# A change to a kernel

A Trainium2 kernel in raw Bass. Each change is traced through the code before it is run; then its result is given, and at the end why.

## The inputs

From the reference program:

~~~python
D_MODEL = 1024
BATCH = 1
SEQ = 512
DEPTH = 1
N_MIXERS = 2
N_HYENA_LAYERS = (DEPTH + N_MIXERS - 1) // N_MIXERS
N_NA_LAYERS = DEPTH // N_MIXERS
GRID_W = 64
RMS_EPS = 1e-6
HY_SHORT_CONV = 3
HY_EMB_DIM = 33
HY_N_BANDS = (HY_EMB_DIM - 1) // 2
HY_FILTER_WIDTH = 64
HY_FAST_DECAY_PCT = 0.3
HY_SLOW_DECAY_PCT = 1.5
HY_DECAY_TARGET = 1e-2
NA_HEADS = 16
NA_HEAD_DIM = D_MODEL // NA_HEADS
NA_KH = 8
NA_KW = 16
FFN_HIDDEN = -(-8 * D_MODEL // (3 * 256)) * 256
DEPTH_2 = 2
CHUNK = 64
N_MEM = 256
A_GROUPS = 4
A_GROUP_DIM = 128
A_WIDTH = A_GROUPS * A_GROUP_DIM
A_BLOCK = 128
FOX_HEADS = 8
FOX_HEAD_DIM = 64
FOX_WIDTH = FOX_HEADS * FOX_HEAD_DIM
Q_BLOCK = 128
POOL_WINDOWS = (2, 4, 8, 16)
POOL_GROUP_DIM = 128
POOL_WIDTH = len(POOL_WINDOWS) * POOL_GROUP_DIM
CONV_WIDTH = 512
CONV_K = 3
MIX_WIDTH = 1024
EVEN_IN = 2 * A_WIDTH + 3 * FOX_WIDTH + FOX_HEADS
ODD_IN = POOL_WIDTH + 3 * CONV_WIDTH
XA_HEADS = 4
XA_HEAD_DIM = 128
XA_WIDTH = XA_HEADS * XA_HEAD_DIM
def setup_inputs(seed=0):
    out = dict(first_inputs(seed))
    for name, value in second_inputs(seed + 1).items():
        if name != "x":
            out[name + "_2"] = value
    return out
def setup_inputs(seed=0):
    import zlib
    import numpy as np
    out = dict(_drawn_inputs(seed))
    spreads = {}
    factors = {'norm_ffn': 2.74,
     'hy_f_b1': 8.0,
     'hy_f_b2': 8.0,
     'hy_f_b3': 8.0,
     'hy_f_freq': 8.0,
     'g_xa_2': 8.0,
     'g_mem_2': 5.503,
     'xa_gq_2': 8.0,
     'xa_gk_2': 8.0,
     'e_g_qn_2': 6.017,
     'e_g_kn_2': 5.236,
     'o_s_pool_2': 2.932}
    for name, (base, spread) in spreads.items():
        noise = np.random.default_rng([zlib.crc32(name.encode()), seed]).standard_normal(out[name].shape)
        drawn = base * np.exp(spread * noise) if base else spread * noise
        out[name] = __import__('jax').numpy.asarray(drawn.astype(out[name].dtype))
    for name, factor in factors.items():
        out[name] = (out[name] * factor).astype(out[name].dtype)
    return out
~~~

## The kernel

This version passes the check below. Parts that the changes do not touch are left out, as marked.

~~~python
import math
from contextlib import ExitStack, contextmanager
import numpy as np
import concourse.bass as bass
from concourse import mybir
P = 128
T = 512
D = 1024
KT = D // P
TT = T // P
FF = -(-(8 * D) // (3 * 256)) * 256
FT = FF // P
# ... lines 13 to 18 left out
HEADS, HD = 8, 64
XH, XD = 4, 128
# ... lines 21 to 69 left out
TAPS_AFTER = {2: (0, 0), 3: (0, 1), 4: (0, 2), 5: (0, 3), 7: (1, 0), 8: (1, 1), 9: (1, 2), 10: (1, 3)}
PAIRS = HEADS // 2
# ... lines 72 to 74 left out
        for qt in range(TT):
# ... lines 76 to 83 left out
def fox_vector_steps():
    order, waiting = [], []
    def scores(p, qt):
# ... lines 87 to 89 left out
    for qt in range(TT):
        scores(0, qt)
    for p in range(PAIRS):
        for qt in range(TT):
# ... lines 94 to 99 left out
            elif waiting:
                order.append(waiting.pop())
# ... lines 102 to 104 left out
FOX_PE, FOX_DVE = fox_steps(), fox_vector_steps()
# ... lines 106 to 115 left out
def counted_loop(eng, trips, counts):
# ... lines 117 to 121 left out
    for c, per in counts.items():
        assert c.n - start[c] == per, (c.sem, c.n - start[c], per)
        c.i, c.n = None, c.n + per * (trips - 1)
def build(nc, ins, out):
# ... lines 126 to 155 left out
    a_hi = at("a_hi", [P, KT, T], F32R)
    a_lo = at("a_lo", [P, KT, T], F32R)
# ... lines 158 to 164 left out
    decay_r = at("decay_r", [104, T], F32R, offset=sumsq_at)
# ... lines 166 to 168 left out
    def c(name, n, lo=0):
        return ca[:, CA[name] + lo:CA[name] + lo + n]
    def par(name, k=0, rows=P):
        return param[0:rows, COL[name] + k:COL[name] + k + 1]
# ... lines 173 to 236 left out
    k_hi = late("k_hi", [P, 4, T], F32R)
    k_lo = late("k_lo", [P, 4, T], F32R)
    q_hi = put("q_hi", [P, 4, T], F32R)
    q_lo = put("q_lo", [P, 4, T], F32R)
    v_at = pos[0]
    values = put("values", [P, TT, T])
    late, _ = area(v_at)
    q_raw = late("q_raw", [P, TT, T])
    sel_r = put("sel_r", [104, HEADS], F32R)
    ident_r = put("ident_r", [P, P], F32R)
# ... lines 247 to 249 left out
    mask_r, mask_0 = masks[:, 0:2 * P], masks[:, P:3 * P]
# ... lines 251 to 257 left out
    k_raw = late("k_raw", [P, TT, T])
# ... lines 259 to 264 left out
    def turned(p, qt, j=None):
# ... lines 266 to 303 left out
    acc = ctx.enter_context(nc.psum_tensor("acc", [P, 4, 512], F32))
    aux = ctx.enter_context(nc.psum_tensor("aux", [P, 4, 512], F32))
    def sem(name):
        return ctx.enter_context(nc.semaphore(name))
# ... lines 308 to 312 left out
    acc_ready = sem("acc_ready")
    acc_free = sem("acc_free")
    aux_ready = sem("aux_ready")
# ... lines 316 to 343 left out
    assert DOWN[-1][1] == FT
# ... lines 345 to 349 left out
    mark, acc_mark = {}, {}
    def small_inputs(eng):
# ... lines 352 to 359 left out
        for name in PARAM_64:
            eng.dma_start(row_b[r - P:r - P + 1, :].rearrange("a (two c) -> a two c", two=2),
                          ins[name].rearrange("a (two c) -> a two c", two=1).to_broadcast([1, 2, 64]))\
# ... lines 363 to 372 left out
            eng.dma_start(dst, ins[name][0]).then_inc(in_filter, 16)
    def half_inputs(eng, half):
        ch = slice(half * HALF, (half + 1) * HALF)
        for r in range(2):
            eng.dma_start(f_wout[64 * r:64 * (r + 1), :], ins["hy_f_wout"][0].rearrange("p (r c) -> p r c", r=2)[:, r, ch])\
                .then_inc(in_half[half], 16)
            eng.dma_start(decay[:, r, :], ins["hy_decay"][0, r:r + 1, ch].to_broadcast([P, HALF]))\
                .then_inc(in_half[half], 16)
    block = ctx.enter_context(nc.Block())
    @block.tensor
    def _(pe):
        lo_seen, acc_freed, aux_freed = Count(w_lo_ready), Count(acc_free), Count(aux_free)
        inputs, squares, scaled = Count(pe_input), Count(sq_ready), Count(probs_scaled)
        n_acc, n_aux, scores = [0], [0], [0]
        def block_done(outs):
# ... lines 388 to 393 stand in the diff
                pe.wait_ge(acc_free, acc_freed.next())
            n_acc[0] += 1
            return acc[:, (n_acc[0] - 1) % 4, :]
        def open_aux(name=None):
            if n_aux[0] >= 4:
                pe.wait_ge(aux_free, aux_freed.next())
            mark[name] = n_aux[0]
            n_aux[0] += 1
            return aux[:, (n_aux[0] - 1) % 4, :]
        def aux_result(name):
            pe.wait_ge(aux_free, mark[name] + 1)
        def operand(k=1):
            pe.wait_ge(pe_input, inputs.next(k))
        def second_half():
# ... lines 408 to 416 left out
        def exact(o, l_hi, l_lo, r_hi, r_lo, start, stop):
            nc.tensor.matmul(o, l_hi, r_hi, start=start, stop=False)
            nc.tensor.matmul(o, l_hi, r_lo, start=False, stop=False)
            return nc.tensor.matmul(o, l_lo, r_hi, start=False, stop=stop)
        def acc_result(name):
            pe.wait_ge(acc_free, acc_mark[name] + 1)
        def wide_block(r_hi, r_lo, kt=KT, outs=2, between=None, wait_from=KT, n=T, rows=P, name=None,
                       inside=None, each=None, low_from=KT, late_from=None):
            wh, wl = block_in(kt, rows * outs, whole=kt * rows * outs <= HALF_BLK)
            order = [(o, k) for o in range(outs) for k in range(kt)]
            if late_from is not None:
# ... lines 428 to 431 left out
            for o, k in order:
                if k == 0:
                    banks.append(open_acc((name, o)))
                if each and o == 0:
                    each(k)
                if k >= wait_from and o == 0:
                    operand()
                if k >= low_from and o == 0:
                    pe.wait_ge(c_lo_ready, k - low_from + 1)
                if inside and o == 1 and k == kt // 2:
                    inside()
                if o == 0 and k * rows * outs == HALF_BLK:
                    second_half()
                cs = slice(o * rows, (o + 1) * rows)
                last = exact(banks[o][0:rows, 0:n], wh[:, k, cs], wl[:, k, cs], r_hi[:, k, 0:n], r_lo[:, k, 0:n],
                             k == 0, k == kt - 1)
                if k == kt - 1:
                    last.then_inc(acc_ready, 1)
# ... lines 450 to 464 stand in the diff
                        ts = slice(t * P, (t + 1) * P)
# ... lines 466 to 475 stand in the diff
            operand()
            bank = open_aux("stats")
            nc.tensor.matmul(bank, ones_r[:, :], sum_hi[:, :], start=True, stop=False)
            nc.tensor.matmul(bank, ones_r[:, :], sum_lo[:, :], start=False, stop=True).then_inc(aux_ready, 1)
        def stats_columns(*sums):
            bank = open_aux("stats_columns")
            for j, s in enumerate(sums):
                for t in range(TT):
                    last = nc.tensor.matmul(bank[:, TT * j + t:TT * j + t + 1], s[:, t * P:(t + 1) * P], ones[:, 0:1],
                                            start=True, stop=True)
            last.then_inc(aux_ready, 1)
        def transposes(name, parts, in_acc=False):
            bank = open_acc(name) if in_acc else open_aux(name)
            for j, part in enumerate(parts):
                n = part.shape[0]
                last = nc.tensor.transpose(bank[:, j * P:j * P + n], part, ident[0:n, 0:n])
            last.then_inc(acc_ready if in_acc else aux_ready, 1)
        def plain(name, l, r, rows=P, n=T):
            bank = open_aux(name)
            nc.tensor.matmul(bank[0:rows, 0:n], l, r, start=True, stop=True).then_inc(aux_ready, 1)
        def out_projection(r_hi, r_lo, ready=0, after_first=None, low_from=KT):
            for j in range(4):
                wide_block(r_hi, r_lo, wait_from=ready if j == 0 else KT, low_from=low_from if j == 0 else KT,
                           late_from=min(ready, low_from) if j == 0 else None)
# ... lines 500 to 506 left out
        def layer(j):
            if j:
                pe.wait_ge(sine_ready, j)
            plain(("layer", j), (fw1, fw2, fw3)[j][:, :], hbuf[0:64, :] if j else feat[:, :], rows=P if j == 2 else 64)
        pe.wait_ge(in_ident, 16)
        pe.wait_ge(in_gain, 16)
        transposes("gain", [row_a[0:8, :]])
# ... lines 514 to 526 left out
        def taps(half, n):
# ... lines 528 to 531 left out
            banks = [open_aux(("taps", half, n, r)) for r in range(2)]
            if last_taps:
                open_aux("spare")
            for r in range(2):
                rows = slice(64 * r, 64 * (r + 1))
                nc.tensor.matmul(banks[r], h3[rows, n * P:(n + 1) * P], f_wout[rows, :], start=True, stop=True)\
                    .then_inc(aux_ready, 2 if last_taps and r else 1)
        def x_tile(k):
            if 0 < k < KT - 3:
                x_transposes(k + 3)
            aux_result(("x", k))
        def x_roots():
            operand()
            bank = open_aux("x roots")
            for t in range(TT):
                last = nc.tensor.matmul(bank[:, t * P:(t + 1) * P], small[:, 32 + t:33 + t].to_broadcast([P, P]), ident,
                                        start=True, stop=True)
            last.then_inc(aux_ready, 1)
        for b in range(12):
            between = {1: lambda: layer(1)}.get(b)
            each = x_tile if b == 0 else None
            if b - 1 in TAPS_AFTER:
                between = lambda b=b: taps(*TAPS_AFTER[b - 1])
            wide_block(a_hi, a_lo, between=between, each=each, inside=parameters if b == 0 else None)
# ... lines 556 to 559 left out
        def signal(half, in_acc):
            for t in range(TT):
                par, j = t // 2, t % 2
                transposes(("s", half, t), [s_t[:, 4 * half + ct, 256 * j:256 * (j + 1)]
                                            .rearrange("c (n two) -> c two n", two=2)[:, par, :] for ct in range(4)],
                           in_acc=in_acc)
        def tap_norms():
# ... lines 567 to 575 left out
            last.then_inc(aux_ready, 4)
        def forward(what, half, f, in_acc, middle=None):
            for par in range(2):
                if par and middle:
                    middle()
                for trig in range(2):
# ... lines 582 to 591 left out
                    last.then_inc(acc_ready if in_acc else aux_ready, 1)
        def inverse(half, in_acc):
            banks = [open_acc(("y", half, ct)) if in_acc else open_aux(("y", half, ct)) for ct in range(4)]
            for j in range(2):
                for odd, ready in enumerate((y_even_ready, y_odd_ready)):
                    pe.wait_ge(ready, 2 * half + j + 1)
                    ns = slice(256 * odd, 256 * (odd + 1))
                    for ct in range(4):
# ... lines 600 to 602 left out
                        if (j, odd) == (1, 1):
                            last.then_inc(acc_ready if in_acc else aux_ready, 1)
# ... lines 605 to 618 left out
        acc_result(("s", 1, TT - 1))
# ... lines 620 to 622 left out
        block_done(24)
# ... lines 624 to 630 left out
        block_done(4)
        operand(4)
        out_projection(c_hi, c_lo, ready=KT, low_from=4)
# ... lines 634 to 636 left out
        def swiglu(last=False):
            wide_block(a_hi, a_lo, inside=stats, wait_from=0, late_from=KT - 2)
            wide_block(a_hi, a_lo)
            with counted_loop(pe, FT // 2 - 1, {lo_seen: 4, acc_freed: 4}):
                for _ in range(2):
                    wide_block(a_hi, a_lo)
            block_outs.extend([2, 2] * (FT // 2 - 2))
            n_acc[0] += 4 * (FT // 2 - 2)
            h_in, first = [0], n_acc[0]
            for pair in range(4):
                banks = []
                for k0, k1 in DOWN:
                    wh, wl = block_in(k1 - k0, 256)
                    for o in range(2):
                        if k0 == 0:
                            banks.append(open_acc())
                        cs = slice(o * P, (o + 1) * P)
                        for k in range(k0, k1):
                            if h_in[0] == k:
                                operand()
# ... lines 657 to 663 left out
                        if k1 == FT:
                            mm.then_inc(acc_ready, 1)
                    if k1 != FT:
                        mm.then_inc(w_passed, 1)
                    block_done(2 if k1 == FT else 0)
# ... lines 669 to 674 left out
        def even_sums():
            pe.wait_ge(acc_free, n_acc[0] - 2)
            stats_columns(sumsq, tmp[4])
        def even_roots():
            operand()
            for first in (40, 44):
                bank = open_aux("roots")
                for t in range(TT):
                    last = nc.tensor.matmul(bank[:, t * P:(t + 1) * P], small[:, first + t:first + t + 1].to_broadcast([P, P]),
                                            ident, start=True, stop=True)
                last.then_inc(aux_ready, 1)
        def gmlp(g):
            bank = open_aux(("gmlp", g))
# ... lines 688 to 690 left out
            last.then_inc(aux_ready, 1)
        def gmlps():
            operand()
# ... lines 694 to 696 left out
                gmlp(g)
        wide_block(a_hi, a_lo, inside=even_sums, wait_from=0, late_from=KT - 2)
        wide_block(a_hi, a_lo, between=even_roots)
        pe.wait_ge(in_even, 16 * 4)
        transposes("w_sp", [w_sp[:, g, :] for g in range(4)])
        token_blocks(a_hi, a_lo, TT, name="g")
        wh, wl = block_in(KT, 8, whole=True)
        bank = open_acc("f")
        open_acc("f spare")
        for k in range(KT):
            last = exact(bank[0:8, :], wh[:, k, :], wl[:, k, :], a_hi[:, k, :], a_lo[:, k, :], k == 0, k == KT - 1)
        last.then_inc(acc_ready, 2)
        block_done(2)
        token_blocks(a_hi, a_lo, TT, name="q", inside=gmlps)
# ... lines 711 to 726 stand in the diff
                for kt in range(kts):
                    qs = slice(P if kt == kts - 1 else 0, 2 * P)
                    out_cs = slice(2 * P * i + qs.start, 2 * P * (i + 1))
                    for j in range(2):
                        cs = slice(P * p + HD * j, P * p + HD * (j + 1))
                        last = nc.tensor.matmul(bank[HD * j:HD * (j + 1), out_cs], values[:, kt, cs], pt[i][p % 2][:, j, kt, qs],
                                                start=kt == 0, stop=kt == kts - 1)
            last.then_inc(aux_ready, 1)
        def mixed_out(o, ks):
            wh, wl = mixed_w
            cs = slice(o * P, (o + 1) * P)
# ... lines 738 to 761 stand in the diff
                if qt < 2:
                    transposes(("T", p, qt, 0), tiles[0] + tiles[1])
                else:
                    for j in range(2):
                        transposes(("T", p, qt, j), tiles[j])
            elif what == "O":
                mixed_values(p)
            else:
                mixed_w = block_in(KT, 256)
                mixed_banks = [open_acc(("mixed", o)) for o in range(2)]
                mixed_out(0, range(4))
        second_half()
        for k in range(4, KT - 1):
            aux_result(("O", k - 4))
            mixed_out(0, (k,))
        mixed_out(1, range(4))
        mixed_values(PAIRS - 1)
        mixed_out(1, range(4, KT - 1))
        aux_result(("O", PAIRS - 1))
        for o in range(2):
            mixed_out(o, (KT - 1,)).then_inc(acc_ready, 1)
        block_done(2)
# ... lines 784 to 786 left out
        def cross(layer):
            def key_transposes():
                for m in range(2):
                    acc_result((("key", layer), m))
                    transposes(("key", layer, m), [k_tok[:, m, h * P:(h + 1) * P] for h in range(XH)])
            def query_columns(h):
# ... lines 793 to 798 left out
                if h % 2:
                    last.then_inc(aux_ready, 1 if h == 1 else 3)
            def before_second_query(k):
                if k == 2:
                    query_banks.append(open_aux("query_columns"))
# ... lines 804 to 808 left out
            def scores_of(h, parts=(0, 1)):
                acc_result((("query", layer, h // 2), h % 2))
                for j in parts:
                    bank = open_acc(("cross", layer, h, j))
                    scores[0] += 1
                    for e in range(2):
                        qs = slice((2 * j + e) * P, (2 * j + e + 1) * P)
                        last = exact(bank[:, e * M:(e + 1) * M], xq_hi[:, h, qs], xq_lo[:, h, qs],
                                     xk_hi[:, h, :], xk_lo[:, h, :], True, True)
                    last.then_inc(acc_ready, 1)
# ... lines 819 to 823 left out
            def mix(h):
                aux_result(("turned", layer, h, 1))
                if h == 0:
                    aux_result(("value", layer, 1))
                hs = slice(h * P, (h + 1) * P)
                bank = open_aux(("mixed", layer, h))
# ... lines 830 to 832 left out
                last.then_inc(aux_ready, 1)
            aux_result(("mem", layer, 3))
            token_blocks(m_hi, m_lo, 2, name=("key", layer))
            wide_block(a_hi, a_lo, wait_from=0, name=("query", layer, 0))
            key_transposes()
            query_banks = []
            wide_block(a_hi, a_lo, name=("query", layer, 1), each=before_second_query, inside=lambda: query_columns(1))
            aux_result(("key", layer, 1))
            query_banks.append(open_aux("query_columns"))
# ... lines 842 to 845 left out
            value_banks = [open_aux(("value", layer, m)) for m in range(2)]
            def values(b):
                wh, wl = block_in(4, 512)
                for m in range(2):
                    ms = slice(m * P, (m + 1) * P)
# ... lines 851 to 858 left out
            values(0).then_inc(w_passed, 1)
# ... lines 860 to 874 left out
            def crossed(k, outs):
                aux_result(("mixed", layer, k))
                for o in outs:
                    cs = slice(o * P, (o + 1) * P)
                    last = exact(banks[o], wh[:, k, cs], wl[:, k, cs], xo_hi[:, k, :], xo_lo[:, k, :], k == 0, k == 3)
                    if k == 3:
                        last.then_inc(acc_ready, 1)
# ... lines 882 to 894 left out
        wide_block(a_hi, a_lo, inside=stats, wait_from=0, late_from=KT - 2)
# ... lines 896 to 907 left out
        out_projection(yo_hi, yo_lo, ready=4, after_first=lambda: memory_transposes(1))
        cross(1)
        swiglu(last=True)
    @block.vector
    def _(dve):
        V = nc.vector
# ... lines 914 to 916 left out
        n_acc, n_aux = [0], [0]
# ... lines 918 to 936 left out
        def take_acc():
            settle()
            dve.wait_ge(acc_ready, acc_done.next())
            n_acc[0] += 1
            return acc[:, (n_acc[0] - 1) % 4, :]
        def free_acc(ins, again=False):
            signal_with(ins, acc_read)
            if again:
                settle()
        def take_aux():
            settle()
            dve.wait_ge(aux_ready, aux_done.next())
            n_aux[0] += 1
            return aux[:, (n_aux[0] - 1) % 4, :]
        def free_aux(ins, again=False):
            signal_with(ins, aux_read)
            if again:
                settle()
# ... lines 955 to 978 left out
        def halve(hi, lo, src, last=for_pe):
# ... lines 980 to 991 left out
        def add_square(k, sums, square, last=None):
# ... lines 993 to 1025 left out
        for k in range(KT):
# ... lines 1027 to 1030 left out
            bank, gain = take_aux(), par("norm_mix", k)
# ... lines 1032 to 1037 left out
        def layer_argument(j):
            rows = P if j == 2 else 64
# ... lines 1040 to 1131 left out
        def signal_sums(in_acc, last=for_act):
# ... lines 1133 to 1143 left out
        def products(half, f, in_acc):
# ... lines 1145 to 1147 left out
            for sign in range(2):
# ... lines 1149 to 1152 left out
                if (f, sign) == (0, 0):
                    dve.wait_ge(acc_ready, acc_mark[("G", half, 1, 3)] + 1)
# ... lines 1155 to 1174 left out
        dve.wait_ge(aux_free, mark["norms"] + 1)
# ... lines 1176 to 1192 left out
        signal_sums(True, last=step)
# ... lines 1194 to 1222 left out
        def final_residual():
# ... lines 1224 to 1226 left out
            for k in range(KT):
# ... lines 1228 to 1234 left out
                late.append((k, bank))
# ... lines 1236 to 1238 left out
            free_acc(V.tensor_tensor(sumsq[:, :], sumsq[:, :], bank, ALU.add), again=True)
        swiglu(final_residual)
        sums, s12, rcol, eps_of = small[:, 52:60], small[:, 48:52], small[:, 40:44], small[:, 76:80]
        free_aux(V.tensor_copy(sums, take_aux()[:, 0:8]), again=True)
# ... lines 1243 to 1249 left out
        free_aux(V.tensor_copy(rstd[:, :], take_aux()), again=True)
        for i in range(3):
            free_acc(V.tensor_tensor(tmp[i][:, :], take_acc(), rstd[:, :], ALU.mult))
        rms1 = take_aux()
        for k in range(KT):
            ins = V.scalar_tensor_tensor(x[:, k, :], x[:, k, :], par("norm_final", k), rms1, ALU.mult, ALU.mult)
        free_aux(ins)
        free_acc(V.tensor_tensor(tmp[3][:, :], take_acc(), rstd[:, :], ALU.mult))
        free_aux(V.tensor_copy(w_sp[:, :, :].rearrange("p g t -> p (g t)"), take_aux()), again=True)
# ... lines 1259 to 1265 left out
        for t in range(2):
            g_rows = g_tok[:, t, :].rearrange("p (g c) -> p g c", g=4)
            scale = row_small[:, 16 + 4 * t:20 + 4 * t].rearrange("p (g one) -> p g one", one=1).to_broadcast([P, 4, P])
            V.tensor_tensor(g_rows, g_rows, scale, ALU.mult).then_inc(g_scaled_first, 1)
        acc_read.next(TT)
        n_acc[0] += TT
        acc_done.next(TT)
        dve.wait_ge(acc_free, acc_read.value())
        take_acc()
        f_bank = acc[:, (n_acc[0] - 1) % 4, :]
        take_acc()
# ... lines 1277 to 1282 left out
        step(V.memset(decay_r[:, :].bitcast(F32), 0.0))
        def decays():
            acted()
            f1 = tmp[4][0:8, :]
            step(V.scalar_tensor_tensor(gate[:, :], gate[:, :], 0.0, gate_log[:, :], ALU.min, ALU.subtract))
            step(V.tensor_tensor_scan(f1, ones[0:8, 0:1].to_broadcast([8, T]), gate[:, :], 0.0, ALU.mult, ALU.add))
            step(V.tensor_scalar(decay_r[0:8, :], f1, -1.0, None, ALU.mult))
            for r in (32, 96):
                step(V.scalar_tensor_tensor(decay_r[r:r + 8, :], f1, -1.0, decay_r[0:8, :].bitcast(F32), ALU.mult, ALU.subtract))
            for_pe(V.tensor_scalar(decay_r[64:72, :], f1, -1.0, None, ALU.mult))
        def spatial_gate(g):
            bank = take_aux()
            step(V.scalar_tensor_tensor(bank.rearrange("p (n t) -> p n t", n=TT), bank.rearrange("p (n t) -> p n t", n=TT),
                                        par("e_g_v_2", g), bs_bc[:, g:g + 1, :].to_broadcast([P, TT, P]), ALU.mult, ALU.add))
            free_aux(V.tensor_tensor(u_t[:, g, :], bank, u_t[:, g, :], ALU.mult), again=True)
# ... lines 1298 to 1303 left out
        def normalized_heads(raw, first, end):
            scr = [row_small[:, 32 * i:32 * (i + 1)] for i in range(4)]
            row_sums, mult, half, square = scr
            for t in range(first, end):
                acted()
                step(V.tensor_reduce(row_sums[:, 8 * t:8 * t + 8], by_head(tmp[t][:, :]), axis=AX.X, op=ALU.add))
            cs = slice(8 * first, 8 * end)
            by_time = row_sums[:, cs].rearrange("p (t h) -> p t h", h=HEADS)
            step(V.scalar_tensor_tensor(by_time, by_time, 1.0 / HD,
                                        eps_of[:, first:end].rearrange("p (t one) -> p t one", one=1)
                                        .to_broadcast([P, end - first, HEADS]), ALU.mult, ALU.add))
            root(mult[:, cs], row_sums[:, cs], 1, (half[:, cs], square[:, cs]), psum=False, eps=0.0)
            n_acc[0] += end - first
            acc_done.next(end - first)
            dve.wait_ge(acc_free, acc_read.next(end - first))
            for t in range(first, end):
# ... lines 1320 to 1330 stand in the diff
        decays()
        spatial_low(0)
        spatial_low(1)
        spatial_gate(2)
        normalized_heads(q_raw, 0, 2)
        spatial_low(2)
        normalized_heads(q_raw, 2, 4)
        spatial_gate(3)
        spatial_low(3)
# ... lines 1340 to 1348 stand in the diff
            return aux[:, (n_aux[0] - 1) % 4, :]
        exp_done = {}
# ... lines 1351 to 1356 stand in the diff
                exp_done[p, qt] = acc_read.next(2)
                for_act(V.tensor_reduce(small[:, 8 + 2 * qt:10 + 2 * qt], acc[:, b:b + 2, 0:n], axis=AX.X, op=ALU.max,
                                        negate=True))
            elif what == "R":
                dve.wait_ge(acc_free, exp_done[p, qt])
                signal_with(V.reciprocal(small[:, 24 + 2 * qt:26 + 2 * qt], small[:, 16 + 2 * qt:18 + 2 * qt]), inverted)
            elif what == "T":
                for j in range(1 if qt < 2 else 2):
                    free_aux(V.tensor_copy(turned(p, qt, j), from_bank(next_aux(), qt)))
            else:
                bank = next_aux()
                acted()
                halve(ye_hi[:, 4 + p, :], ye_lo[:, 4 + p, :], bank, last=free_aux)
        def memory(layer):
            acted()
            step(V.tensor_scalar(small[:, 28:30], small[:, 22:24], EPS / D, EPS * EPS, ALU.mult, ALU.add))
            root(small[:, 20:22], small[:, 22:24], D, (small[:, 24:26], small[:, 26:28]), psum=False)
            for j in range(4):
                bank = take_aux()
                acted()
                for e in range(2):
                    k = 2 * j + e
                    ins = V.scalar_tensor_tensor(m_lo[:, k, :], bank[:, e * M:(e + 1) * M], par("g_mem_2", 8 * layer + k),
                                                 m_hi[:, k, :].bitcast(F32), ALU.mult, ALU.subtract)
                free_aux(ins)
        residual(lambda k: ("g_xa_2", k), after_second=lambda: memory(0))
        def heads(ap):
            return ap.rearrange("p (h c) -> p h c", h=XH)
        def cross(layer):
            key_gain, rk, rq = small[:, 1:2], small[:, 32:40], small[:, 96:112]
            step(V.scalar_tensor_tensor(key_gain, par("xa_gq_2", layer), XD ** -0.5, par("xa_gk_2", layer),
                                        ALU.mult, ALU.mult))
            banks = []
            for m in range(2):
                banks.append(take_acc())
                acted()
                step(V.tensor_reduce(small[:, 40 + 4 * m:44 + 4 * m], heads(tmp[m][:, :]), axis=AX.X, op=ALU.add))
# ... lines 1394 to 1396 left out
            for m in range(2):
                scale = small[:, 32 + 4 * m:36 + 4 * m].rearrange("p (h one) -> p h one", one=1).to_broadcast([P, XH, P])
                free_acc(V.tensor_tensor(heads(k_tok[:, m, :]), heads(banks[m]), scale, ALU.mult), again=True)
            def query_low(i):
                bank = take_acc()
                acted()
                free_acc(V.tensor_tensor(xq_lo[:, i, :], bank, xq_hi[:, i, :].bitcast(F32), ALU.subtract))
            for i in range(2):
                query_low(i)
            for m in range(2):
                bank = take_aux()
                acted()
                ms = slice(m * P, (m + 1) * P)
                free_aux(V.scalar_tensor_tensor(xk_lo[:, :, ms], heads(bank), key_gain, xk_hi[:, :, ms].bitcast(F32),
                                                ALU.mult, ALU.subtract))
            query_low(2)
            def columns(first):
                bank = take_aux()
                eps, cs = small[:, 72:76], slice(4 * first, 4 * first + 8)
# ... lines 1416 to 1419 left out
                step(V.scalar_tensor_tensor(by_head(half), by_head(bank[:, 0:8]), 0.5 / XD,
                                            eps.rearrange("p (one t) -> p one t", one=1).to_broadcast([P, 2, TT]),
# ... lines 1422 to 1424 left out
                for n_step in range(3):
                    step(V.tensor_tensor(t, half, y, ALU.mult))
                    step(V.tensor_tensor(t, t, y, ALU.mult))
                    ins = V.scalar_tensor_tensor(y, t, 1.5, y, ALU.subtract, ALU.mult)
                    (free_aux if n_step == 2 else step)(ins)
                settle()
            exp_done = {}
            def scores_of(h, parts=(0, 1)):
                for j in parts:
                    i = (2 * h + j) % 4
                    bank = take_acc()
# ... lines 1436 to 1560 left out
    def _(act):
        S = nc.scalar
        evac, results, steps, inputs = Count(acc_free), Count(act_result), Count(act_step), Count(act_input)
        outs_done, passed = Count(acc_ready), Count(w_passed)
        raw = [Count(r, 16) for r in raw_ready]
        n_split = [0]
        def split_next():
# ... lines 1568 to 1570 left out
            act.wait_ge(raw_ready[b % 2], raw[b % 2].next())
            if b >= 2:
                outs = block_outs[b - 2]
                if outs:
                    act.wait_ge(acc_ready, outs_done.next(outs))
# ... lines 1576 to 1578 left out
            for half in BLK_HALVES:
                S.activation(dst[:, half], w_raw[b % 2][:, half], ACT.Copy).then_inc(w_hi_ready, 1)
            n_split[0] += 1
        def result(ins):
            ins.then_inc(act_result, 1)
# ... lines 1584 to 1590 left out
        def new_x(k, gain, also=None):
# ... lines 1592 to 1598 left out
        def residual(gain, blocks=4, per=2, after_second=None, last_block_first=False):
# ... lines 1600 to 1613 left out
        def sine(j):
            act.wait_ge(aux_free, mark[("layer", j)] + 1)
            rows = P if j == 2 else 64
            S.activation((h3 if j == 2 else hbuf)[0:rows, :], hbuf[0:rows, :], ACT.Sin).then_inc(sine_ready, 1)
        for k in range(KT):
# ... lines 1619 to 1621 left out
            act.wait_ge(aux_ready, n + 1)
# ... lines 1623 to 1640 left out
        def even_odd_hi(half, n):
            S.activation(e_hi[half][:, n, :], eo[:, 0, n, :], ACT.Copy)
            S.activation(o_hi[half][:, n, :], eo[:, 1, n, :], ACT.Copy).then_inc(eo_hi_ready, 1)
        def tap_halves(half, n):
# ... lines 1645 to 1649 left out
            S.activation(tap_abs[1][:, :], aux[:, last % 4, :], ACT.Abs)                .then_inc(aux_free, 3 if (half, n) == (1, TT - 1) else 2)
# ... lines 1651 to 1674 left out
        def banks_of(name):
            if name in acc_mark:
                act.wait_ge(acc_ready, acc_mark[name] + 1)
                return acc
            act.wait_ge(aux_ready, mark[name] + 1)
            return aux
        def freed(name):
            if name in acc_mark:
                act.wait_ge(acc_free, acc_mark[name] + 1)
            else:
                act.wait_ge(aux_free, mark[name] + 1)
# ... lines 1686 to 1700 left out
        def filter_copy(half, f, in_acc):
# ... lines 1702 to 1706 left out
            S.activation(g_pm[:, f, 0, :, :], banks[:, 0:2, :], ACT.Copy).then_inc(acc_free if in_acc else aux_free, 2)
# ... lines 1708 to 1710 left out
            S.activation(odd_part[:, :, :], banks[:, 2:4, :], ACT.Copy).then_inc(acc_free if in_acc else aux_free, 2)
        def gated_high(half, ct):
# ... lines 1713 to 1715 left out
            result(ins_) if half == 0 else ins_.then_inc(c_hi_ready, 1)
# ... lines 1717 to 1720 left out
        act.wait_ge(aux_ready, mark["norms"] + 1)
        S.activation(small[:, 32:40], aux[:, mark["norms"] % 4, 0:8], ACT.Copy).then_inc(aux_free, 4)
# ... lines 1723 to 1741 left out
        for k in range(KT):
            n = mark[("x again", k)]
            act.wait_ge(aux_ready, n + 1)
            S.activation(x[:, k, :], aux[:, n % 4, :], ACT.Copy).then_inc(aux_free, 1)
# ... lines 1746 to 1753 left out
        def total():
            act.wait_ge(acc_free, evac.value())
            result(S.activation(sum_hi[:, :], sumsq[:, :], ACT.Copy))
        def hidden_pair(first):
            for j in range(2):
# ... lines 1759 to 1761 left out
                result(S.activation(tmp[j][:, :], tmp[j][:, :], ACT.Silu))
            for j in range(2):
# ... lines 1764 to 1767 left out
                result(S.activation(h_hi[:, first + j, :], tmp[2 + j][:, :], ACT.Copy))
        def swiglu(each):
# ... lines 1770 to 1772 left out
            with counted_loop(act, FT // 2 - 1, {raw[0]: 1, raw[1]: 1, outs_done: 4, evac: 4, inputs: 2}) as i:
# ... lines 1774 to 1781 left out
        def final_square(k):
            S.activation(tmp[k % 2][:, :], x[:, k, :], ACT.Square, scale=par("norm_final", k))
        swiglu(lambda k: new_x(k, small[:, 80 + k:81 + k], also=final_square))
        for dst, src in ((w_sp[:, :, :], ins["e_w_s_2"][0].rearrange("g t s -> t g s")),
                         (bs_bc[:, :, :].rearrange("p g t -> p (g t)"),
                          ins["e_b_s_2"].rearrange("a g t -> a (g t)").to_broadcast([P, T])),
# ... lines 1788 to 1796 left out
        S.activation(ident_r[:, :], ident, ACT.Copy)
        for i, scale in ((0, 0.0), (1, 1.0), (2, 0.0)):
            S.activation(masks[:, i * P:(i + 1) * P], c("mask", P) if scale else ident, ACT.Copy, scale=scale)
        act.wait_ge(in_even, 16 * 4)
        S.activation(sel_r[:, :], sel_raw[:, :], ACT.Copy)
        split_next()
        for t in range(TT):
            if t == TT - 1:
                split_next()
            n = acc_mark[("g", t)]
            act.wait_ge(acc_ready, n + 1)
            S.activation(g_tok[:, t, :], acc[:, n % 4, :], ACT.Gelu_apprx_tanh, scale=small[:, 40 + t:41 + t]).then_inc(acc_free, 1)
            act.wait_ge(acc_free, n + 1)
            result(S.activation(tmp[t][:, :], g_tok[:, t, :], ACT.Square))
        evac.next(TT)
        given()
        for t in (2, 3):
            for g in range(4):
                v = g_tok[:, t, g * P:(g + 1) * P]
                ins_ = S.activation(v, v, ACT.Copy, scale=row_small[:, 16 + 4 * t + g:17 + 4 * t + g])
            ins_.then_inc(g_scaled, 1)
        split_next()
        given()
        evac.next(2)
        step(S.activation(tmp[4][0:8, :], gate[:, :], ACT.Abs))
        step(S.activation(gate_log[:, :], tmp[4][0:8, :], ACT.Exp, scale=-1.0))
        result(S.activation(gate_log[:, :], gate_log[:, :], ACT.Ln, bias=1.0))
        def spatial_high(g):
            act.wait_ge(aux_free, mark[("gmlp", g)] + 1)
            result(S.activation(ye_hi[:, g, :], u_t[:, g, :], ACT.Copy))
        def raw_squares(name, raw, first, end):
            for t in range(first, end):
                n = acc_mark[(name, t)]
                act.wait_ge(acc_ready, n + 1)
                result(S.activation(tmp[t][:, :], acc[:, n % 4, :], ACT.Square))
                act.wait_ge(acc_free, n)
# ... lines 1833 to 1841 stand in the diff
        raw_squares("q", q_raw, 0, 2)
        spatial_high(2)
        raw_squares("q", q_raw, 2, 4)
        split_next()
        spatial_high(3)
        heads_high("q", q_hi, small[:, 1:2])
        split_next()
        raw_squares("k", k_raw, 0, 4)
        evac.next(2 * TT)
        split_next()
        heads_high("k", k_hi, par("e_g_kn_2"))
        split_next()
        def load_memory(layer):
            act.dma_start(mem[:, :, :], ins["mem_2"][0].rearrange("(m p) d -> p m d", p=P)).then_inc(in_mem[layer], 16)
        S.activation(small[:, 4:5], small[:, 40:41], ACT.Exp, scale=0.0)
        evac.next(TT)
        for what, p, qt in FOX_PE + [("O", PAIRS - 1, 0)]:
            n = P * (qt + 1)
            if (what, p) == ("O", PAIRS - 1):
                split_next()
            if what == "S":
                given()
                for j in range(2):
                    evac.next()
                    i = 2 * qt + j
                    bank = acc[:, acc_mark[("S", p, qt, j)] % 4, 0:n]
                    S.activation(prob_e[j][qt][:, :], bank, ACT.Exp, bias=small[:, 8 + i:9 + i],
                                 accum_out=small[:, 16 + i:17 + i]).then_inc(acc_free, 1)
                if (p, qt) == (PAIRS - 1, TT - 1):
                    load_memory(0)
            elif what == "O":
                m = mark[("O", p)]
                act.wait_ge(aux_ready, m + 1)
                result(S.activation(ye_hi[:, 4 + p, :], aux[:, m % 4, :], ACT.Copy))
        def memory(layer):
# ... lines 1877 to 1880 left out
            result(ins_)
            for j in range(4):
                n = mark[("mem", layer, j)]
                act.wait_ge(aux_ready, n + 1)
                for e in range(2):
                    k = 2 * j + e
                    ins_ = S.activation(m_hi[:, k, :], aux[:, n % 4, e * M:(e + 1) * M], ACT.Copy,
                                        scale=par("g_mem_2", 8 * layer + k))
                result(ins_)
        residual(lambda k: ("g_xa_2", k), after_second=lambda: memory(0), last_block_first=True)
        def cross(layer):
            def acc_bank(name):
                n = acc_mark[name]
                act.wait_ge(acc_ready, n + 1)
                return acc[:, n % 4, :]
            def aux_bank(name):
                n = mark[name]
                act.wait_ge(aux_ready, n + 1)
                return aux[:, n % 4, :]
            def query(i):
                bank = acc_bank((("query", layer, i // 2), i % 2))
                S.activation(sq_xq[:, i, :], bank, ACT.Square).then_inc(sq_ready, 1)
                result(S.activation(xq_hi[:, i, :], bank, ACT.Copy))
            def exponentials(h, parts=(0, 1)):
                for j in parts:
# ... lines 1906 to 1908 left out
                    if h >= 2:
                        for e in range(2):
                            c, m = 4 * h + 2 * j + e, 2 * i + e
                            shifted = S.activation(small[:, 88 + m:89 + m], small[:, 128 + m:129 + m], ACT.Copy,
                                                   scale=small[:, 96 + c:97 + c])
                        step(shifted)
                    for e in range(2):
                        c, s = 4 * h + 2 * j + e, 8 + 4 * (h % 3) + 2 * j + e
                        ins_ = S.activation(xp[h % 3][:, 2 * j + e, :], bank[:, e * M:(e + 1) * M], ACT.Exp,
                                            scale=small[:, 96 + c:97 + c], bias=small[:, 88 + 2 * i + e:89 + 2 * i + e],
                                            accum_out=small[:, s:s + 1])
                    ins_.then_inc(acc_free, 1)
            def turned_high(h):
                for j in range(2):
                    bank = aux_bank(("turned", layer, h, j))
                    result(S.activation(xpt_hi[h % 2][:, :, j * M:(j + 1) * M], bank.rearrange("p (m q) -> p m q", m=2), ACT.Copy))
            def mixed_high(h):
                result(S.activation(xo_hi[:, h, :], aux_bank(("mixed", layer, h)), ACT.Copy))
            split_next()
            for m in range(2):
                result(S.activation(tmp[m][:, :], acc_bank((("key", layer), m)), ACT.Square))
# ... lines 1930 to 1933 left out
            for m in range(2):
                bank = aux_bank(("key", layer, m))
                result(S.activation(xk_hi[:, :, m * P:(m + 1) * P], bank.rearrange("p (h c) -> p h c", h=XH), ACT.Copy,
                                    scale=small[:, 1:2]))
# ... lines 1938 to 1946 left out
            for m in range(2):
                act.wait_ge(values_ready, 2 * layer + m + 1)
                result(S.activation(xv_hi[:, m, :], aux[:, mark[("value", layer, m)] % 4, :], ACT.Copy,
                                    scale=small[:, 20 + m:21 + m]))
# ... lines 1951 to 1968 left out
        for j in range(2):
# ... lines 1970 to 1972 left out
            if j == 0:
                for g in range(4):
                    n = mark[("pool", g)]
                    act.wait_ge(aux_ready, n + 1)
# ... lines 1977 to 1989 left out
    def _(pool):
# ... lines 1991 to 1996 left out
        def add_taps(half, n):
            pool.wait_ge(aux_free, mark[("taps", half, n, 1)] + 1)
# ... lines 1999 to 2025 left out
        def odd_spectrum(half, f, freed, marks):
            pool.wait_ge(freed, marks[("S", half, f, 3)] + 1)
            nc.gpsimd.tensor_tensor(y_raw[half][:, 4 + f:8:2, :], y_part[half][:, f, 0, :, :], y_part[half][:, f, 1, :, :],
                                    ALU.subtract).then_inc(y_odd_ready, 1)
# ... lines 2030 to 2051 left out
        for ct in range(4):
            k = 4 + ct
            pool.wait_ge(c_hi_ready, ct + 1)
            nc.gpsimd.tensor_tensor(c_lo[:, k, :], s_t[:, k, :], c_hi[:, k, :].bitcast(F32), ALU.subtract).then_inc(c_lo_ready, 1)
# ... lines 2056 to 2092 left out
    def _(sp):
# ... lines 2094 to 2103 left out
        def rows(w):
# ... lines 2105 to 2168 left out
        for k in range(KT):
            sp.wait_ge(aux_free, mark[("out", k)] + 1)
# ... lines 2171 to 2189 left out
~~~

## The check

Each version is built for the chip and then run in the instruction-level simulator with its race detector on. The run must end, and the outputs must be finite and agree with the reference within bounds. A version can fail by a data race, a semaphore race, a deadlock, NaN or inf, wrong values, a read of memory that it has not written, or a refusal by the build. The simulator fills memory that was never written with NaN and refuses most reads of bytes that still belong to an earlier tile.

## Change 1, to the kernel above

~~~diff
--- before.py
+++ after.py
@@ -388,6 +388,9 @@
             block_outs.append(outs + scores[0] if outs else 0)
             if outs:
                 scores[0] = 0
+        def scores_end():
+            n, scores[0] = scores[0], 0
+            return n
         def open_acc(name=None):
             acc_mark[name] = n_acc[0]
             if n_acc[0] >= 4:
@@ -450,15 +453,16 @@
                     if between and o == 0:
                         between()
             block_done(outs)
-        def token_blocks(l_hi, l_lo, tiles, name=None, between=None, inside=None):
+        def token_blocks(l_hi, l_lo, tiles, name=None, between=None, inside=None, behind=None):
             banks = []
+            opened, ready = (open_aux, aux_ready) if behind else (open_acc, acc_ready)
             for b in range(2):
                 wh, wl = block_in(4, 512)
                 for t in range(tiles):
                     if inside and (b, t) == (0, 2):
                         inside()
                     if b == 0:
-                        banks.append(open_acc((name, t)))
+                        banks.append(opened((name, t)))
                     for k in range(4):
                         if t == 0 and k == 2:
                             second_half()
@@ -466,10 +470,12 @@
                         last = exact(banks[t], l_hi[:, 4 * b + k, ts], l_lo[:, 4 * b + k, ts], wh[:, k, :], wl[:, k, :],
                                      b == 0 and k == 0, b == 1 and k == 3)
                     if b == 1:
-                        last.then_inc(acc_ready, 1)
+                        last.then_inc(ready, 1)
+                        if behind:
+                            behind(t)
                 if b == 0:
                     last.then_inc(w_passed, 1)
-                block_done(tiles if b else 0)
+                block_done(0 if b == 0 else scores_end() if behind else tiles)
                 if between and b == 0:
                     between()
         def stats():
@@ -711,16 +717,38 @@
         def head_transposes(name, raw):
             pe.wait_ge(raw_scaled, 1 if name == "q" else 2)
             for i in range(PAIRS):
-                transposes((name, i), [raw[:, t, i * P:(i + 1) * P] for t in range(TT)])
+                transposes((name, i), [raw[:, t, i * P:(i + 1) * P] for t in range(TT)], in_acc=name == "k")
+            if name == "k":
+                scores[0] += PAIRS
+        def head_scores(p, qt):
+            n = P * (qt + 1)
+            banks = [open_acc(("S", p, qt, j)) for j in range(2)]
+            scores[0] += 2
+            n = max(n, 2 * P)
+            for l, r in ((q_hi, k_hi), (q_hi, k_lo), (q_lo, k_hi)):
+                for j in range(2):
+                    rows = slice(HD * j, HD * (j + 1))
+                    nc.tensor.matmul(banks[j][:, 0:n], l[rows, p, qt * P:(qt + 1) * P], r[rows, p, 0:n],
+                                     start=l is q_hi and r is k_hi, stop=False)
+            for j in range(2):
+                h, rows = 2 * p + j, slice(HD * j, HD * j + 40)
+                nc.tensor.matmul(banks[j][:, 0:n], sel_r[rows, h:h + 1].to_broadcast([40, P]), decay_r[rows, 0:n],
+                                 start=False, stop=False)
+            for j in range(2):
+                nc.tensor.matmul(banks[j][:, n - 2 * P:n], ident_r[:, :], mask_r if qt else mask_0,
+                                 start=False, stop=True).then_inc(acc_ready, 1)
+        def first_scores(t):
+            if t == 0:
+                operand()
+                acc_result(("k", PAIRS - 1))
+                assert n_acc[0] % 2 == 0
+            head_scores(0, t)
         token_blocks(a_hi, a_lo, TT, name="k", between=lambda: head_transposes("q", q_raw))
-        token_blocks(a_hi, a_lo, TT, name="v", between=lambda: head_transposes("k", k_raw))
-        operand()
-        aux_result(("k", PAIRS - 1))
-        assert n_acc[0] % 2 == 0
+        token_blocks(a_hi, a_lo, TT, name="v", between=lambda: head_transposes("k", k_raw), behind=first_scores)
         def mixed_values(p):
             aux_result(("T", p, TT - 1, 1))
             if p == 0:
-                acc_result(("v", TT - 1))
+                aux_result(("v", TT - 1))
             bank = open_aux(("O", p))
             for i in range(2):
                 kts = 2 + 2 * i
@@ -738,24 +766,9 @@
             for k in ks:
                 last = exact(mixed_banks[o], wh[:, k, cs], wl[:, k, cs], ye_hi[:, k, :], ye_lo[:, k, :], k == 0, k == KT - 1)
             return last
-        for what, p, qt in FOX_PE:
-            n = P * (qt + 1)
+        for what, p, qt in FOX_PE[TT:]:
             if what == "S":
-                banks = [open_acc(("S", p, qt, j)) for j in range(2)]
-                scores[0] += 2
-                n = max(n, 2 * P)
-                for l, r in ((q_hi, k_hi), (q_hi, k_lo), (q_lo, k_hi)):
-                    for j in range(2):
-                        rows = slice(HD * j, HD * (j + 1))
-                        nc.tensor.matmul(banks[j][:, 0:n], l[rows, p, qt * P:(qt + 1) * P], r[rows, p, 0:n],
-                                         start=l is q_hi and r is k_hi, stop=False)
-                for j in range(2):
-                    h, rows = 2 * p + j, slice(HD * j, HD * j + 40)
-                    nc.tensor.matmul(banks[j][:, 0:n], sel_r[rows, h:h + 1].to_broadcast([40, P]), decay_r[rows, 0:n],
-                                     start=False, stop=False)
-                for j in range(2):
-                    nc.tensor.matmul(banks[j][:, n - 2 * P:n], ident_r[:, :], mask_r if qt else mask_0,
-                                     start=False, stop=True)                        .then_inc(acc_ready, 1)
+                head_scores(p, qt)
             elif what == "T":
                 pe.wait_ge(probs_scaled, scaled.next(2))
                 tiles = [[prob_e[j][qt][:, kt * P:(kt + 1) * P] for kt in range(qt + 1)] for j in range(2)]
@@ -1320,11 +1333,11 @@
                 scale = mult[:, 8 * t:8 * t + 8].rearrange("p (h one) -> p h one", one=1).to_broadcast([P, HEADS, HD])
                 ins = V.tensor_tensor(by_head(raw[:, t, :]), by_head(raw[:, t, :]), scale, ALU.mult)
             (signal_with if end == TT else lambda ins, _: step(ins))(ins, scaled)
-        def heads_low(hi, lo, gain):
+        def heads_low(hi, lo, gain, in_acc=False):
             for i in range(PAIRS):
-                bank = take_aux()
+                bank = take_acc() if in_acc else take_aux()
                 acted()
-                free_aux(V.scalar_tensor_tensor(lo[:, i, :], bank, gain, hi[:, i, :].bitcast(F32), ALU.mult, ALU.subtract))
+                (free_acc if in_acc else free_aux)(V.scalar_tensor_tensor(lo[:, i, :], bank, gain, hi[:, i, :].bitcast(F32), ALU.mult, ALU.subtract))
         step(V.tensor_scalar(small[:, 1:2], par("e_g_qn_2"), HD ** -0.5, None, ALU.mult))
         spatial_gate(0)
         spatial_gate(1)
@@ -1340,9 +1353,7 @@
         heads_low(q_hi, q_lo, small[:, 1:2])
         normalized_heads(k_raw, 0, 2)
         normalized_heads(k_raw, 2, 4)
-        heads_low(k_hi, k_lo, par("e_g_kn_2"))
-        for t in range(TT):
-            free_acc(V.tensor_scalar(values[:, t, :], take_acc(), rcol[:, t:t + 1], None, ALU.mult))
+        heads_low(k_hi, k_lo, par("e_g_kn_2"), in_acc=True)
         def next_aux():
             dve.wait_ge(aux_ready, aux_done.next())
             n_aux[0] += 1
@@ -1351,6 +1362,8 @@
         for what, p, qt in FOX_DVE + [("O", PAIRS - 1, 0)]:
             n = P * (qt + 1)
             if what == "S":
+                if p == 0:
+                    free_aux(V.tensor_scalar(values[:, qt, :], next_aux(), rcol[:, qt:qt + 1], None, ALU.mult))
                 dve.wait_ge(acc_ready, acc_done.next(2))
                 b = n_acc[0] % 4
                 n_acc[0] += 2
@@ -1833,9 +1846,13 @@
                 S.activation(raw[:, t, :], acc[:, n % 4, :], ACT.Copy).then_inc(acc_free, 1)
         def heads_high(name, hi, gain):
             for i in range(PAIRS):
-                n = mark[(name, i)]
-                act.wait_ge(aux_ready, n + 1)
-                result(S.activation(hi[:, i, :], aux[:, n % 4, :], ACT.Copy, scale=gain))
+                if name == "k":
+                    n, bank = acc_mark[(name, i)], acc
+                    act.wait_ge(acc_ready, n + 1)
+                else:
+                    n, bank = mark[(name, i)], aux
+                    act.wait_ge(aux_ready, n + 1)
+                result(S.activation(hi[:, i, :], bank[:, n % 4, :], ACT.Copy, scale=gain))
         spatial_high(0)
         spatial_high(1)
         split_next()
~~~

### Trace

1. Hunks in order.
 - `scores_end` is added. It returns `scores[0]` and zeroes it, for `block_outs`.
 - `token_blocks` gains `behind`. With it, banks come from `open_aux`, the last matmul increments `aux_ready`, `behind(t)` runs after each tile, and the closing `block_done` takes `scores_end()`.
 - `head_transposes("k")` moves to `acc` and adds `PAIRS` to `scores[0]`. The score matmuls move into `head_scores`. `first_scores` runs inside block "v". The `operand()` and the wait for the last k transpose move there, and `mixed_values` waits on `aux_result(("v", 3))`.
 - PE loops over `FOX_PE[TT:]` and calls `head_scores`.
 - DVE `heads_low` gains `in_acc`, and k uses it.
 - The four `values` evacuations leave the place after `heads_low` and go into the "S" steps with p == 0, read through `next_aux()`.
 - ACT `heads_high("k")` reads `acc_mark[("k", i)]`, bank in `acc`, with a wait on `acc_ready`.

2. Are the ring counts kept? Before, `acc` held k tokens 4, v 4, then scores. Now it holds k tokens 4, k transposes 4, then scores. DVE takes four acc banks in `heads_low(k)` where it took four for v. ACT's `evac.next(TT)` before the FOX loop stood for v's four frees and now stands for the four transposes. The total is 4 in both cases.

3. Do `block_outs` still add up? Block v b = 0 ends with `block_done(0)`. Then `between` makes `scores[0]` 4, and four `first_scores` add 2 each, giving 12. `scores_end()` clears to 0 before `outs + scores[0]` is evaluated, since it is the argument, so 12 is appended. The mixed block then gets 2 + 24 = 26. Sum 38, against 4 + 34 = 38 before. The split that waits for v's second block, counted over ACT's `split_next` calls, is the one at `("O", PAIRS-1)`. All pair-0 scores are out by then.

4. Aux order. PE opens q transposes 4, then v 4, then T banks. DVE takes q in `heads_low(q)`, then v(qt) at each S(0, qt). `fox_vector_steps` begins with `scores(0, qt)` for qt 0..3, so the four v takes precede any T of the later loop, as far as printed lines show. PE emits v(t) before the scores of t, and DVE takes them in that order. For S(0,2), `open_acc` waits for the exponentials of S(0,0), which need v(0) and S(0,0), both issued earlier. No cycle arises here. Whether the first four entries of `FOX_PE` are S(0,0..3) is in left-out lines.

5. `values` shares bytes with `q_raw` (`area(v_at)`). The q transposes read `q_raw` on PE. DVE waits for their `aux_ready` in `heads_low(q)` before any write to `values`. That closes the overwrite. The DVE operand is one PSUM tensor with a [P,1] scalar and an SBUF output, which is legal.

6. New names are next: who owns `acc_mark[("k", i)]`? `open_acc` writes `acc_mark[name] = n_acc[0]`. The call `token_blocks(a_hi, a_lo, TT, name="k", ...)` opens `open_acc((name, t))`, so keys ("k",0)..("k",3) get K, K+1, K+2, K+3. Later `transposes((name, i), ..., in_acc=name == "k")` calls `open_acc(("k", i))` for i = 0..3. `PAIRS` is 8 // 2 = 4. The same four keys are now rewritten to K+4..K+7. Before the change the transposes went to `mark`, a different dictionary, so both meanings lived side by side. For q they still do.

7. Does anyone read the token meaning afterwards? The ACT function is traced after the whole PE function, since it reads dictionary entries that PE fills. `raw_squares("k", k_raw, 0, 4)` executes `n = acc_mark[(name, t)]` and `act.wait_ge(acc_ready, n + 1)`. For t = 0, n is K+4 instead of K, so the wait is for K+5. The bank index `n % 4` is the same, so only the waits differ.

8. Can `acc_ready` reach K+5 at that point? Through the k tokens it reaches K+4. Block v now increments `aux_ready`, so it adds nothing. The next increment is k transpose 0. PE issues it in `head_transposes("k")` after `pe.wait_ge(raw_scaled, 2)`. The second `raw_scaled` comes from DVE's `normalized_heads(k_raw, 2, 4)`, where `end == TT`. Before that, `normalized_heads(k_raw, 0, 2)` calls `acted()` for t = 0 and reduces `tmp[t]`, the square that ACT is to write in `raw_squares`. ACT is halted before that square.
   The cycle: ACT waits for acc_ready K+5, PE waits for raw_scaled 2, DVE waits for ACT's result of k square 0.

9. Could an earlier operation break it? ACT's preceding work (heads_high q, the splits for v's blocks up to there) does not add to `acc_ready`. PE runs v b = 0 and then halts at `raw_scaled`. The scores lie behind that wait in PE order. A spare `act_result` is not available either, because `acted()` counts one per result and the q steps use theirs in the unchanged order. The count cannot be met on any schedule.

10. Other places, briefly. `operand()` moved later in PE order than nothing that increments `pe_input` differently: gmlps' operand still comes first and the `decays` one second. `acc_result(("k", PAIRS - 1))` reads the rewritten mark, K+7, as intended. `heads_high("k")` also means the transposes, correctly. Only `raw_squares` gets the wrong meaning.

11. Weighing. Counts, ring order and overlays close. The dictionary key collision is certain, and it makes ACT wait for transposes that depend on ACT's own squares. It precedes any wrong number, and no unordered access was found before it. The forecast is a hang in the k head phase, with ACT, PE and DVE each waiting on the next.

Verdict before the run: it deadlocks (chance of passing: 4 in 100).

### Result

The version deadlocked.

~~~text
DeadlockException: Deadlock detected!
simulate(): machine quiescent with 15 timeline(s) still parked — deadlock:
  Core 0: PE waits for DVE, DVE waits for ACT, ACT waits for PE.
  The program has branches, so an instruction said to be still to come may never run.
  Core 0: PE is stuck at I-2943 (EventSemaphore, just before kern
~~~

## Trying a fix

Trace steps 6 to 8 found this fault: the four k transposes overwrite the token entries of `acc_mark`. In the message, which is cut, ACT waiting for PE is the wait for K+5, PE waiting for DVE is `raw_scaled`, probably I-2943, and DVE waiting for ACT is `acted()`.

~~~diff
--- before.py
+++ after.py
@@ -718,5 +718,6 @@
             pe.wait_ge(raw_scaled, 1 if name == "q" else 2)
             for i in range(PAIRS):
-                transposes((name, i), [raw[:, t, i * P:(i + 1) * P] for t in range(TT)], in_acc=name == "k")
+                transposes(("k heads", i) if name == "k" else (name, i),
+                           [raw[:, t, i * P:(i + 1) * P] for t in range(TT)], in_acc=name == "k")
             if name == "k":
                 scores[0] += PAIRS
@@ -741,5 +742,5 @@
             if t == 0:
                 operand()
-                acc_result(("k", PAIRS - 1))
+                acc_result(("k heads", PAIRS - 1))
                 assert n_acc[0] % 2 == 0
             head_scores(0, t)
@@ -1848,5 +1849,5 @@
             for i in range(PAIRS):
                 if name == "k":
-                    n, bank = acc_mark[(name, i)], acc
+                    n, bank = acc_mark[("k heads", i)], acc
                     act.wait_ge(acc_ready, n + 1)
                 else:
~~~

`raw_squares` again reads K to K+3 and waits only for token matmuls, while `heads_high` and `first_scores` read K+4 to K+7 under their own key. No count changes and no memory is added. The hang may have hidden a second fault: exponentials now run while block v still reads `a_hi` and `a_lo`, and the placement of `prob_e` is in left-out lines, as is the order of `FOX_PE`. The printed counts close, so passing is likelier. Chance of passing: 80 in 100.

The patched version passed the check.

The pass confirms that the separate key ends the hang and that the overlap feared in the forecast fails nothing in the check; the patched version was not run on a chip. The patch cures the fault, gives up no part of the change and adds no wait. The forecast's "waits only for token matmuls" is false: `raw_squares` also has `act.wait_ge(acc_free, n)`. `FOX_PE` and `prob_e` were named as left out. No other printed place needs mending.

## Why change 1 failed

The rule comes from the code: a wait must not need an increment that lies behind a result which the waiter itself issues only after that wait. Before the change the k transposes kept their marks in `mark` and the k tokens theirs in `acc_mark`, so equal keys did no harm. The q transposes are still protected in this way. The waits are emitted instructions, so by the code a chip would hang too (not run).

The trace in hindsight. The trace's forecast of a deadlock was right, by the true cause. Steps 6 to 8 decided it.

One false step: step 10 says "`operand()` moved later in PE order". It stood after the whole of block v and now runs after the first tile of that block's second half, which is earlier.

Step 4 said that the first four `FOX_PE` entries lay in left-out lines. Step 9's claim that `acted()` "counts one per result" also rested on a definition not printed, and the deadlock supports it. The patched version keeps the bank counts, the `block_outs` sums and the `values` order of steps 2 to 5, so its pass settles those doubts for the check.

To carry over. When results move from one ring to another that keeps its marks in a dictionary by name, list the keys already in that dictionary and the engines that read them later; a rewritten mark can turn an early wait into one for an increment behind the waiter.
